# A change to a kernel

A Trainium2 kernel in raw Bass. Each change is traced through the code before it is run; then its result is given, and at the end why.

## The inputs

From the reference program:

~~~python
D_MODEL = 1024
BATCH = 1
SEQ = 512
DEPTH = 2
CHUNK = 64
Q_BLOCK = 128
RMS_EPS = 1e-6
ROPE_THETA = 500000.0
MLA_ROPE_THETA = 10000.0
MACARON_WEIGHT = 0.5
N_MOD = 9
D_FF = 2816
FOX_HEADS = 8
FOX_HD = 64
FOX_GATE_BIAS = 3.0
DSA_HEADS = 8
DSA_HD = 64
DSA_ROT = DSA_HD // 4
IDX_HEADS = 4
IDX_HD = 64
IDX_ROT = IDX_HD // 4
DSA_TOPK_MAX = 256
MLA_HEADS = 8
MLA_NOPE = 128
MLA_ROPE = 64
MLA_V = 128
MLA_Q_LORA = 384
MLA_KV_LORA = 256
MLA_DOWN = MLA_Q_LORA + MLA_KV_LORA + MLA_ROPE
HYB_SIZES = (FOX_HEADS * FOX_HD, FOX_HEADS * FOX_HD, FOX_HEADS * FOX_HD, FOX_HEADS,
             DSA_HEADS * DSA_HD, DSA_HEADS * DSA_HD, DSA_HEADS * DSA_HD,
             IDX_HEADS * IDX_HD, IDX_HEADS, IDX_HD)
HYB_IN = sum(HYB_SIZES)
HYB_OUT = FOX_HEADS * FOX_HD + DSA_HEADS * DSA_HD
N_EVEN = (DEPTH + 1) // 2
N_ODD = DEPTH // 2
D_FF_2 = 4 * D_MODEL
EPS = 1e-6
NEG_BIG = -1e30
M_HEADS = 4
M_DIM = D_MODEL // 16
M_WIDTH = M_HEADS * M_DIM
M_CONV = 4
M_CHUNK = 128
def setup_inputs(seed=0):
    out = dict(first_inputs(seed))
    for name, value in second_inputs(seed + 1).items():
        if name != "x":
            out[name + "_2"] = value
    return out
def setup_inputs(seed=0):
    import zlib
    import numpy as np
    out = dict(_drawn_inputs(seed))
    spreads = {}
    factors = {'norm_g': 5.083,
     'fox_b_f': 3.504,
     'mla_q_norm': 8.0,
     'mla_kv_norm': 8.0,
     'mlstm_norm_g_2': 8.0,
     'diff_q_norm_g_2': 7.515,
     'diff_k_norm_g_2': 7.57,
     'diff_subln_g_2': 4.37,
     'hgrn_lb_param_2': 3.283,
     'hgrn_norm_g_2': 8.0}
    for name, (base, spread) in spreads.items():
        noise = np.random.default_rng([zlib.crc32(name.encode()), seed]).standard_normal(out[name].shape)
        drawn = base * np.exp(spread * noise) if base else spread * noise
        out[name] = __import__('jax').numpy.asarray(drawn.astype(out[name].dtype))
    for name, factor in factors.items():
        out[name] = (out[name] * factor).astype(out[name].dtype)
    return out
~~~

## The kernel

This version passes the check below. Parts that the changes do not touch are left out, as marked.

~~~python
import math
from contextlib import ExitStack
import numpy as np
import concourse.bass as bass
from concourse import mybir
F32 = mybir.dt.float32
I32 = mybir.dt.int32
U32 = mybir.dt.uint32
ALU = mybir.AluOpType
ACT = mybir.ActivationFunctionType
AX = mybir.AxisListType
P = 128
T = 512
NB = T // P
D = 1024
DC = D // P
FF = 2816
FC = FF // P
# ... lines 19 to 28 left out
IDX_H = 4
MLA_H = 8
DIFF_H = 4
RING = 4
SLAB = 16 * P
UP0 = 10
N_ADA = DEPTH * N_MOD * D // 256
# ... lines 36 to 46 left out
SMALL = [("norm_g", DEPTH * 3 * DC), ("final_g", DC), ("norm1", DEPTH * DC), ("norm2", DEPTH * DC),
         ("q_norm", 3), ("kv_norm", 2), ("conv", DEPTH * 4 * 4), ("mnorm", DEPTH),
# ... lines 49 to 55 stand in the diff
    done = peel
    if turns >= 2:
        for ch, per in chains:
            ch.enter(per * unroll)
        with eng.Fori(0, turns) as it:
            for ch, _ in chains:
                ch.it = it
            for u in range(unroll):
                body(peel + u, it)
        for ch, _ in chains:
            ch.leave(turns)
        done += turns * unroll
    for r in range(done, n):
        body(r, 0)
class Chain:
    def __init__(self, eng, sem):
        self.eng, self.sem, self.n = eng, sem, 0
        self.it, self.per, self.base = None, 0, 0
    def enter(self, per):
        self.base, self.per = self.n, per
# ... lines 76 to 78 left out
        self.it = None
# ... lines 80 to 83 left out
class Place:
    def __init__(self, eng, sems):
        self.eng, self.sems = eng, sems
        self.slab = self.group = self.ada = 0
        self.norm = self.sq = self.silu = self.tu = self.ur = 0
        self.rope = self.unit = self.prob = self.head = 0
        self.seen = {}
    def got(self, name, n=1):
        self.seen[name] = self.seen.get(name, 0) + n
        self.eng.wait_ge(self.sems(name), self.seen[name])
    def passed(self, name, n=1):
        self.seen[name] = self.seen.get(name, 0) + n
    def groups_taken(self):
        if self.group:
# ... lines 98 to 103 stand in the diff
CQ, CKV, KR, QN, QR, KN, MV = 0, 3, 5, 6, 14, 18, 26
XQ, XK, XO, AQ, AK, HQ, HF, HG, GI, GF, XV, AV, HV, SP = 0, 2, 4, 6, 10, 14, 16, 18, 20, 21, 22, 24, 28, 30
def build(nc, x, small, consts, consts2, pos, adab, w, out):
    with ExitStack() as ctx:
        sems = {}
        def s(name):
            if name not in sems:
                sems[name] = ctx.enter_context(nc.semaphore(name))
            return sems[name]
        def sb(name, shape, dt=F32):
            return ctx.enter_context(nc.sbuf_tensor(name, shape, dt))
        h = sb("h", [P, DC, T])
        u = sb("u", [P, DC, T])
        big = sb("big", [P, 32, T])
        ring = sb("ring", [P, RING, SLAB])
        ada_in = sb("ada_in", [P, 2, DC * 256])
# ... lines 120 to 123 left out
        modb = sb("modb", [P, N_ADA * 2])
        gain = sb("gain", [P, DC])
        gate = sb("gate", [P, DC])
        tmp = sb("tmp", [P, 2, 2 * T])
        rt = sb("rt", [P, T])
        rstd = sb("rstd", [P, T])
        sq = sb("sq", [P, 2, T])
        tabs = sb("tabs", [P, 4, T])
        S = sb("S", [P, 2, T])
        E = sb("E", [P, 4, T])
        ET = sb("ET", [P, 2, T])
        st = sb("st", [P, 64])
# ... lines 136 to 147 stand in the diff
        def gate_row(rows, i):
            return tmpf[rows, i * T:(i + 1) * T] if i < 4 else tabs[rows, i - 4, :]
        def ones_row(rows, n=T):
            return cc("ones", 0, 1)[rows, :].to_broadcast([rows.stop - rows.start, n])
        def sp_(name, a=0, n=1):
            return sm[:, SOFF[name][0] + a:SOFF[name][0] + a + n]
# ... lines 154 to 173 left out
        def beside(pl, name):
            n, _, ada = WIDTH[name]
            return min(n, N_ADA - (UP0 + 1) - pl.ada) if ada else 0
        block = ctx.enter_context(nc.Block())
        @block.sync
# ... lines 179 to 185 stand in the diff
                    sp.wait_ge(s("ada_summed"), at(a - 1, it, RING))
                src = w["ada"][a] if isinstance(it, int) else w["ada"][it * RING + a]
                sp.dma_start(ada_in[:, a % 2, :], src).then_inc(s(f"ada_in{a % 2}"), 16)
# ... lines 189 to 191 left out
            for name, n, width, _ in ORDER:
                n_ada = beside(pl, name)
                if name == consts2_at:
                    sp.wait_ge(s("ada_summed"), N_ADA)
                    sp.dma_start(cst2[:, 0:NCONST2], consts2).then_inc(s("const2_in"), 16)
                def load(k, it):
                    slab = pl.slab + k
                    if slab >= RING:
                        sp.wait_ge(s("lin_done"), at(slab - RING + 1, it, RING))
                    src = w[name][k] if isinstance(it, int) else w[name][it * RING + k]
# ... lines 202 to 208 stand in the diff
            sp.wait_ge(s("lin_taken1"), GROUPS // 2)
            sp.dma_start(out, h[:, :, :]).then_inc(s("out_stored"), 16)
            sp.wait_ge(s("out_stored"), 16)
        @block.tensor
        def _(pe):
            pl = Place(pe, s)
            def mm(o, lhsT, rhs, start=True, stop=True):
                return pe.matmul(o, lhsT=lhsT, rhs=rhs, start=start, stop=stop)
            def ada_sum(a, it):
                pe.wait_ge(s("ada_summed"), at(a + 1, it, RING))
                for f in range(2):
                    last = mm(XB[3][:, f:f + 1], ada_acc[:, f * P:(f + 1) * P], cc("ones", 0, 1))
                last.then_inc(s("ada_col"), 1)
            def linear(name, kind, src, parts=1):
                n, width, _ = WIDTH[name]
                n_ada = beside(pl, name)
                def body(k, it):
                    slab, group = pl.slab + k, pl.group + k // parts
                    slot, p = slab % RING, group % 2
                    per = RING // parts // 2
                    if k % parts == 0 and group >= 2:
                        pe.wait_ge(s(f"lin_taken{p}"), at(group // 2, it, per))
                    pe.wait_ge(s(f"w_in{slot}"), at(16 * (slab // RING + 1), it, 16))
                    r = ring[:, slot, 0:width]
                    if kind == "down":
                        kc = width // P
                        for c in range(kc):
                            last = mm(LP[p][:, 0, :], r[:, blk(c)], src((k % parts) * kc + c),
                                      start=c == 0 and k % parts == 0, stop=c == kc - 1 and k % parts == parts - 1)
                    elif kind == "fm":
                        kc = width // 256
                        for f in range(2):
                            for c in range(kc):
                                last = mm(LP[p][:, f, :], r[:, c * 256 + f * P:c * 256 + f * P + P], src(c),
                                          start=c == 0, stop=c == kc - 1)
                    else:
                        kc = width // 256
                        for b in range(NB):
                            for c in range(kc):
                                last = mm(LPF[p][:, b * 256:(b + 1) * 256], src(c)[:, blk(b)],
                                          r[:, c * 256:(c + 1) * 256], start=c == 0, stop=c == kc - 1)
# ... lines 250 to 256 stand in the diff
            def square_sum(n, weights):
                if pl.norm:
                    pe.wait_ge(s("rt_ready"), pl.norm)
                for c in range(n):
                    pe.wait_ge(s("sq_ready"), pl.sq + c + 1)
                    mm(XB[0][:, :], weights, sq[:, c % 2, :], start=c == 0, stop=c == n - 1)\
# ... lines 263 to 279 stand in the diff
                linear(down, "down", lambda c: big[:, c, :], parts=2)
            def rotate(chunks, weights):
                for i, c in enumerate(chunks):
                    if pl.rope + i >= 2:
                        pe.wait_ge(s("rope_done"), pl.rope + i - 1)
                    mm(XB[1 + (pl.rope + i) % 2][:, :], weights, big[:, c, :]).then_inc(s("rot_done"), 1)
                pl.rope += len(chunks)
            def attention(heads, score, val, hd, maps=1):
                per = P // hd
                n_units = heads * NB
                pl.groups_taken()
# ... lines 291 to 297 stand in the diff
                            k = u0 + n * maps + m
# ... lines 299 to 306 stand in the diff
                        pe.wait_ge(s("probs_done"), k + 1)
                        src = wk[:, 4 + k % 2, :] if maps == 2 else E[:, k % 4, :]
# ... lines 309 to 316 stand in the diff
                            pe.wait_ge(s("o_taken"), g - 1)
                        pe.wait_ge(s("pt_done"), k + 1)
                        o = LP[0][half(hh) if per == 2 else slice(0, P), g % 2, blk(qb)]
                        for b in range(qb + 1):
                            last = mm(o, val(hh, b), ET[:, k % 2, blk(b)], start=b == 0, stop=b == qb)
                        last.then_inc(s("pv_done"), 1)
                pl.unit += n_units * maps
# ... lines 324 to 336 stand in the diff
                last = mm(XB[3][:, 4 * b:4 * b + 4], big[32:36, GT, blk(b)], cc("ident")[32:36, 32:36])
            last.then_inc(s("iw_raw"), 1)
            def fox_score(hh, _, qb, bank):
# ... lines 340 to 348 left out
            for n in range(3 * IDX_H):
                qb, i = n // IDX_H + 1, n % IDX_H
                if n >= 2:
                    pe.wait_ge(s("idx_relu"), n - 1)
                mm(XB[n % 2][:, 0:(qb + 1) * P], big[half(i), IQ + i // 2, blk(qb)],
                   big[half(i), IK, 0:(qb + 1) * P]).then_inc(s("idx_done"), 1)
            pe.wait_ge(s("idx_relu"), 3 * IDX_H)
            def dsa_score(hh, _, qb, bank):
                r = half(hh)
                return mm(bank[:, 0:(qb + 1) * P], big[r, DQ + hh // 2, blk(qb)],
                          big[r, DK + hh // 2, 0:(qb + 1) * P])
            attention(DSA_H, dsa_score, lambda hh, b: dv[:, b, 64 * hh:64 * hh + 64], 64)
            pe.wait_ge(s("o_taken"), pl.head)
# ... lines 362 to 369 stand in the diff
            linear("mlaq", "fm", lambda c: big[:, CQ + c, :])
            linear("mlak", "fm", lambda c: big[:, CKV + c, :])
            linear("mlav", "tm", lambda c: big[:, CKV + c, :])
# ... lines 373 to 378 left out
            attention(MLA_H, mla_score, lambda hh, b: mv[hh // 2][:, b, blk(hh % 2)], P)
            pe.wait_ge(s("o_taken"), pl.head)
# ... lines 381 to 402 stand in the diff
                last.then_inc(s("a_cols"), 1)
                pl.got("conv_silu", 4)
# ... lines 405 to 434 left out
                for cp in range(2):
                    for step in range(10):
                        pl.got("z_ready")
                        for j in range(2):
# ... lines 439 to 452 left out
                            else:
                                for b in range(2):
                                    last = mm(bank[:, b * 256:b * 256 + 256], z[:, blk(b)], z[:, 256:T])
                            last.then_inc(s("level_mm"), 1)
                    pl.got("a_done")
                    for j in range(2):
                        for b in range(NB):
                            v = hv[:, b, 64 * (2 * cp + j):64 * (2 * cp + j) + 64]
                            last = mm(LP[0][half(j), cp, blk(b)], v, wk[:, 2 + j, blk(b)],
                                      start=b == 0, stop=b == NB - 1)
                            if b < NB - 1:
                                o = (0, 384, 640)[b]
                                mm(LP[0][half(j), cp, (b + 1) * P:T], v,
                                   tmp[:, j, o:o + (NB - 1 - b) * P], start=False, stop=False)
                    last.then_inc(s("h_out"), 1)
# ... lines 468 to 475 stand in the diff
        def _(act):
            pl = Place(act, s)
            def f(o, i, fn, **kw):
                return act.activation(o, i, fn, **kw)
            def rms(srcs, size):
                for c, src in enumerate(srcs):
                    if pl.sq + c >= 2:
                        act.wait_ge(s("sq_used"), pl.sq + c - 1)
                    f(sq[:, c % 2, :], src, ACT.Square).then_inc(s("sq_ready"), 1)
                pl.sq += len(srcs)
                act.wait_ge(s("sq_used"), pl.sq)
                if pl.norm:
# ... lines 488 to 516 stand in the diff
                            k = u0 + n * maps + m
                            act.wait_ge(s("smax_done"), k + 1)
                            if maps == 2:
                                if p0 + n >= 2:
                                    act.wait_ge(s("probs_done"), p0 + n - 1)
                            elif p0 + n >= 4:
                                act.wait_ge(s("transposed"), p0 + n - 3)
# ... lines 524 to 532 stand in the diff
                        f(ET[:, k % 2, 0:W], XB[2 + k % 2][:, 0:W], ACT.Copy).then_inc(s("pt_done"), 1)
                pl.unit += n_units * maps
# ... lines 535 to 544 stand in the diff
            def log_sigmoid_parts(row):
                pl.got("gate_abs")
                r = slice(0, row)
                f(gate_row(r, 2), gate_row(r, 2), ACT.Exp, scale=-1.0).then_inc(s("scalar_chain"), 1)
                pl.got("scalar_chain")
                f(gate_row(r, 2), gate_row(r, 2), ACT.Ln, bias=1.0).then_inc(s("gate_ln"), 1)
            log_sigmoid_parts(8)
            attention(FOX_H, 0.125, 64)
            for n in range(3 * IDX_H):
# ... lines 554 to 556 left out
                W = (n // IDX_H + 2) * P
# ... lines 558 to 564 stand in the diff
            pl.groups_taken()
            rms([big[:, CQ + c, :] for c in range(3)], 384)
            rms([big[:, CKV + c, :] for c in range(2)], 256)
            skip("mlaq")
            skip("mlak")
# ... lines 570 to 576 stand in the diff
            pl.got("lb_shifted")
            f(st[:, 22:26], st[:, 18:22], ACT.Exp).then_inc(s("lb_exp"), 1)
# ... lines 579 to 597 stand in the diff
                for c in range(2):
# ... lines 599 to 601 left out
                f(gate_row(slice(0, 4), 6), gate_row(slice(0, 4), 6), ACT.Exp, scale=-1.0).then_inc(s("em_rows"), 1)
                for n in range(4 * NB):
                    hh, b = divmod(n, NB)
                    pl.got("g_diag")
                    bias = tokw[:, 4 * b + hh:4 * b + hh + 1]
                    last = f(E[:, n % 4, 0:P], wk[:, 2 + n % 2, 0:P], ACT.Exp, bias=bias)
                    if b < NB - 1:
                        last = f(E[:, n % 4, P:T - b * P], wk[:, hh % 2, (b + 1) * P:T], ACT.Exp, bias=bias)
# ... lines 610 to 613 left out
                for cp in range(2):
                    f(big[:, HQ + cp, :], big[:, HQ + cp, :], ACT.Silu)
                    f(big[:, HG + cp, :], big[:, HG + cp, :], ACT.Silu)
                    f(wk[:, 4, :], big[:, HF + cp, :], ACT.Sigmoid, scale=-1.0).then_inc(s("scalar_chain"), 1)
# ... lines 618 to 621 left out
                    for step in range(1, 10):
# ... lines 623 to 625 left out
                        f(S[:, step % 2, :], wk[:, step % 2, :], ACT.Exp).then_inc(s("ex_ready"), 1)
# ... lines 627 to 633 stand in the diff
                    p = (g0 + k) % 2
                    f(tmp[:, p, :], LPF[p], ACT.Relu).then_inc(s("silu_done"), 1)
                slab_loop(act, 16, relu)
                skip(f"up{l}")
                skip(f"down{l}", 2)
# ... lines 639 to 646 stand in the diff
                    gp.tensor_scalar(u[:, c, :], u[:, c, :], mod[:, m:m + 1], None, ALU.add)\
                        .then_inc(s("u_ready"), 1)
                pl.tu += DC
            def turn(chunks, t):
                for i, c in enumerate(chunks):
                    k = pl.rope + i
                    if k >= 2:
                        gp.wait_ge(s("rope_done"), k - 1)
                    gp.wait_ge(s("rot_done"), k + 1)
                    gp.tensor_tensor(S[:, k % 2, :], big[:, c, :], t, ALU.mult).then_inc(s("rope_cos"), 1)
                pl.rope += len(chunks)
            gp.wait_ge(s("const_in"), 80)
# ... lines 659 to 663 left out
            shift(1, 1)
# ... lines 665 to 671 stand in the diff
                    for step in range(10):
                        k = (l * 2 + cp) * 10 + step
                        if step == 0:
                            gp.nop().then_inc(s("z_ready"), 1)
# ... lines 676 to 678 left out
                        if k >= 2:
                            gp.wait_ge(s("level_mm"), 2 * (k - 1))
                        z, e, kk, q = (t.rearrange("p (j i b) -> p j i b", i=2, b=b) for t in
                                       (E[:, step % 2, :], S[:, step % 2, :], big[:, SP + cp, :], big[:, HQ + cp, :]))
# ... lines 683 to 688 stand in the diff
            link = Chain(dve, s("vector_chain"))
            tt, ts, stt = dve.tensor_tensor, dve.tensor_scalar, dve.scalar_tensor_tensor
            def ada_acc_(a, it):
                dve.wait_ge(s(f"ada_in{a % 2}"), at(16 * (a // 2 + 1), it, 16 * RING // 2))
                wv = ada_in[:, a % 2, :]
                link(ts(ada_acc[:, :], wv[:, 0:256], csil[:, 0:1], None, ALU.mult))
                for c in range(1, DC):
                    ins = stt(ada_acc[:, :], wv[:, c * 256:(c + 1) * 256], csil[:, c:c + 1], ada_acc[:, :],
                              ALU.mult, ALU.add)
                    if c < DC - 1:
# ... lines 699 to 705 stand in the diff
                    o, b = (t[:, bass.ds(it * 2 * RING + 2 * a, 2)] for t in (mod, modb))
                tt(o, XB[3][:, 0:2], b, ALU.add).then_inc(s("ada_done"), 1)
            def take(name, body, parts=1, chains=()):
                n = WIDTH[name][0]
                n_ada = beside(pl, name)
                def one(k, it):
                    last_slab = pl.slab + (k + 1) * parts
                    dve.wait_ge(s("lin_done"), at(last_slab, it, RING))
                    body(k, it, (pl.group + k) % 2)
                    if n_ada == n or k < n_ada:
                        ada_take(UP0 + pl.ada + k, it)
                        a = UP0 + 1 + pl.ada + k
                        if a < N_ADA or not isinstance(it, int):
# ... lines 719 to 735 stand in the diff
                for c in range(DC):
                    stt(dst[:, c, :], h[:, c, :], gains[:, c:c + 1], rstd[:, :], ALU.mult, ALU.mult)\
                        .then_inc(s("u_scaled"), 1)
# ... lines 739 to 748 left out
            def mod_gate(l, j, weight):
                ada_ready(min(N_ADA, ((l * N_MOD + 3 * j + 3) * DC) // 2))
                link(ts(gate[:, :], mod_vec(l, 3 * j + 2), weight, None, ALU.mult))
            def hidden(k, it, p):
# ... lines 753 to 764 stand in the diff
                    o, g = h[:, at_, :], gate[:, at_]
                    stt(o, LP[p][:, 0:1, :], g, o, ALU.mult, ALU.add).then_inc(s(f"lin_taken{p}"), 1)
                take(down, add, parts=2)
            def residual(l, j, name):
                mod_gate(l, j, 1.0)
                def add(k, it, p):
                    for i in range(2):
                        c = 2 * k + i
                        ins = stt(h[:, c, :], LP[p][:, i, :], gate[:, c:c + 1], h[:, c, :], ALU.mult, ALU.add)
                    ins.then_inc(s(f"lin_taken{p}"), 1)
                take(name, add)
            def plain(dst0):
                def body(k, it, p):
# ... lines 778 to 786 left out
            def turn(chunks, t):
                for i, c in enumerate(chunks):
# ... lines 789 to 792 left out
                    tt(big[:, c, :], wk[:, k % 2, :], S[:, k % 2, :], ALU.add).then_inc(s("rope_done"), 1)
                pl.rope += len(chunks)
                dve.wait_ge(s("rope_done"), pl.rope)
            def attention(heads, scale, hd, mask, dst, maps=1, lam=None):
                per = P // hd
                n_units = heads * NB
                u0, p0, h0 = pl.unit, pl.prob, pl.head
# ... lines 800 to 806 stand in the diff
                        for m in range(maps):
# ... lines 808 to 816 left out
                    if 1 <= n <= n_units:
# ... lines 818 to 827 left out
                        else:
                            q0 = u0 + 2 * i
                            link(ts(stat[:, q % 4, 3:4], stat[:, q % 4, 3:4], lam, None, ALU.mult))
                            link(ts(wk[:, 3, 0:W], E[:, 2 * k % 4, 0:W], stat[:, q0 % 4, 3:4], None, ALU.mult))
                            if k >= 2:
# ... lines 833 to 840 stand in the diff
            def log_sigmoid(src, rows, bias):
                link(ts(gate_row(rows, 0), src, bias, None, ALU.add))
                link(ts(gate_row(rows, 1), gate_row(rows, 0), 0.0, None, ALU.min))
                stt(gate_row(rows, 2), gate_row(rows, 0), -1.0, gate_row(rows, 0), ALU.mult, ALU.max).then_inc(s("gate_abs"), 1)
                pl.got("gate_ln")
# ... lines 846 to 877 stand in the diff
            turn(list(range(DQ, DQ + 8)) + [IQ, IQ + 1, IK], tabs[:, 0, :])
# ... lines 879 to 883 left out
            ts(gate_row(r8, 0), gate_row(r8, 1), -8.0, None, ALU.mult).then_inc(s("cum_ready"), 1)
# ... lines 885 to 962 left out
            dve.nop().then_inc(s("lam_dots"), 1)
# ... lines 964 to 968 left out
            for l in range(DEPTH):
                init = 0.8 - 0.6 * math.exp(-0.3 * l)
                scale_in(u, sp_("norm1", l * DC, DC))
# ... lines 972 to 987 stand in the diff
                    y, xx = wk[:, c % 2, :], big[:, XQ + c, :]
                    tap = [sp_("conv", (l * 4 + c) * 4 + i) for i in range(4)]
# ... lines 990 to 1178 left out
    def put(name, v, at=0, rows=P):
# ... lines 1180 to 1198 left out
    W = {"ada": np.concatenate([_fm(a["ada_w"][l]) for l in range(DEPTH)])}
# ... lines 1200 to 1247 left out
    got = r.results[0]["out"]
    return np.ascontiguousarray(got.transpose(1, 0, 2).reshape(D, T).T)[None]
~~~

## The check

Each version is built for the chip and then run in the instruction-level simulator with its race detector on. The run must end, and the outputs must be finite and agree with the reference within bounds. A version can fail by a data race, a semaphore race, a deadlock, NaN or inf, wrong values, a read of memory that it has not written, or a refusal by the build. The simulator fills memory that was never written with NaN and refuses most reads of bytes that still belong to an earlier tile.

## Change 1, to the kernel above

~~~diff
--- before.py
+++ after.py
@@ -49,7 +49,7 @@
          ("qn", DEPTH), ("kn", DEPTH), ("subln", DEPTH), ("lb", DEPTH * 2), ("hnorm", DEPTH),
          ("cond", DC), ("foxb", 1), ("gateb", DEPTH * 2)]
 SOFF, NSMALL = _offsets(SMALL)
-def slab_loop(eng, n, body, chains=(), unroll=RING, peel=0):
+def slab_loop(eng, n, body, chains=(), unroll=RING, peel=2):
     for r in range(peel):
         body(r, 0)
     turns = (n - peel) // unroll
@@ -98,6 +98,10 @@
             self.eng.wait_ge(self.sems("lin_taken0"), (self.group + 1) // 2)
         if self.group > 1:
             self.eng.wait_ge(self.sems("lin_taken1"), self.group // 2)
+    def chunk_final(self, c, per):
+        g = self.group - DC // per + c // per
+        if self.group:
+            self.eng.wait_ge(self.sems(f"lin_taken{g % 2}"), g // 2 + 1)
 def at(value, it, per):
     return value if isinstance(it, int) else it * per + value
 FQ, FK, DQ, DK, IQ, IK, GT, FV, DV, DMASK = 0, 4, 8, 12, 16, 18, 19, 20, 24, 28
@@ -136,12 +140,14 @@
         stat = sb("stat", [P, 4, 4])
         csil = sb("csil", [P, DC])
         wk = sb("wk", [P, 6, T])
+        sqa = wk[:, 3, :]
         tokw = sb("tokw", [P, 4 * NB])
         tmpf = tmp[:, :, :].rearrange("p a b -> p (a b)")
         cst2 = ada_in[:, :, :].rearrange("p a b -> p (a b)")
         LP = [ctx.enter_context(nc.psum_tensor(f"LP{i}", [P, 2, T], F32)) for i in range(2)]
         XB = [ctx.enter_context(nc.psum_tensor(f"XB{i}", [P, T], F32)) for i in range(4)]
         LPF = [t[:, :, :].rearrange("p a b -> p (a b)") for t in LP]
+        rts, rstds = [rt[:, :], wk[:, 4, :]], [rstd[:, :], wk[:, 5, :]]
         def cc(name, a=0, n=None):
             t, (o, wd) = (cst, COFF[name]) if name in COFF else (cst2, COFF2[name])
             return t[:, o + a:o + (wd if n is None else a + n)]
@@ -179,7 +185,7 @@
         def _(sp):
             pl = Place(sp, s)
             for dst, src in ((sm[:, :], small), (cst[:, :], consts), (h[:, :, :], x),
-                             (sq[:, 0, :].bitcast(I32), pos), (modb[:, :], adab)):
+                             (E[:, 0, :].bitcast(I32), pos), (modb[:, :], adab)):
                 sp.dma_start(dst, src).then_inc(s("const_in"), 16)
             def load_ada(a, it):
                 if a >= 2:
@@ -202,7 +208,7 @@
                     sp.dma_start(ring[:, slab % RING, 0:width], src).then_inc(s(f"w_in{slab % RING}"), 16)
                     if n_ada == n or k < n_ada:
                         load_ada(UP0 + 1 + pl.ada + k, it)
-                slab_loop(sp, n, load, peel=4 if pl.slab == 0 else n_ada if n_ada < n else 0)
+                slab_loop(sp, n, load, peel=4 if pl.slab == 0 else n_ada if 0 < n_ada < n else 2)
                 pl.slab += n
                 pl.ada += n_ada
             sp.wait_ge(s("lin_taken0"), GROUPS // 2 + GROUPS % 2)
@@ -250,7 +256,7 @@
                     last.then_inc(s("lin_done"), 1)
                     if n_ada == n or k < n_ada:
                         ada_sum(UP0 + pl.ada + k, it)
-                slab_loop(pe, n, body, peel=4 if pl.slab == 0 else n_ada if n_ada < n else 0)
+                slab_loop(pe, n, body, peel=4 if pl.slab == 0 else n_ada if 0 < n_ada < n else 2)
                 pl.slab += n
                 pl.group += n // parts
                 pl.ada += n_ada
@@ -263,17 +269,34 @@
                         .then_inc(s("sq_used"), 1)
                 pl.sq += n
                 pl.norm += 1
+            def square_sums(n, weights):
+                for i in range(n):
+                    pe.wait_ge(s("rt_ready"), pl.norm - (i > 0))
+                    pe.wait_ge(s("sq_ready"), pl.sq + 1)
+                    mm(XB[i % 2][:, :], weights, sq[:, i % 2, :]).then_inc(s("sq_used"), 1)
+                    pl.sq += 1
+                    pl.norm += 1
+            def total_sum():
+                if pl.norm:
+                    pe.wait_ge(s("rt_ready"), pl.norm)
+                pl.got("squares_summed")
+                mm(XB[0][:, :], cc("ones"), sqa).then_inc(s("total_ready"), 1)
+                pl.norm += 1
             def norm(modulated):
-                square_sum(DC, cc("ones"))
+                total_sum()
+                first = pl.ur if modulated else pl.tu
+                name = "u_ready" if modulated else "u_scaled"
                 pl.tu += DC
-                if modulated:
-                    pl.ur += DC
-                    pe.wait_ge(s("u_ready"), pl.ur)
-                else:
-                    pe.wait_ge(s("u_scaled"), pl.tu)
+                pl.ur += DC if modulated else 0
+                used = set()
+                def src(c):
+                    if c not in used:
+                        used.add(c)
+                        pe.wait_ge(s(name), first + c + 1)
+                    return u[:, c, :]
+                return src
             def ffn(up, down):
-                norm(True)
-                linear(up, "fm", lambda c: u[:, c, :])
+                linear(up, "fm", norm(True))
                 if up == "gu10":
                     ada_sum(N_ADA - 1, 0)
                 pl.groups_taken()
@@ -291,7 +314,7 @@
                 if pl.rope:
                     pe.wait_ge(s("rope_done"), pl.rope)
                 u0, p0, h0 = pl.unit, pl.prob, pl.head
-                for n in range(n_units + 2):
+                for n in range(n_units + 3):
                     if n < n_units:
                         hh, qb = divmod(n, NB)
                         for m in range(maps):
@@ -299,8 +322,8 @@
                             if k >= 2:
                                 pe.wait_ge(s("smax_done"), k - 1)
                             score(hh, m, qb, XB[k % 2]).then_inc(s("scores_done"), 1)
-                    if 0 <= n - 1 < n_units:
-                        i, qb = n - 1, (n - 1) % NB
+                    if 0 <= n - 2 < n_units:
+                        i, qb = n - 2, (n - 2) % NB
                         k = p0 + i
                         if k >= 2:
                             pe.wait_ge(s("pt_done"), k - 1)
@@ -309,8 +332,8 @@
                         for b in range(qb + 1):
                             last = pe.transpose(XB[2 + k % 2][:, blk(b)], src[:, blk(b)], cc("ident"))
                         last.then_inc(s("transposed"), 1)
-                    if n >= 2:
-                        i = n - 2
+                    if n >= 3:
+                        i = n - 3
                         hh, qb = divmod(i, NB)
                         k, g = p0 + i, h0 + hh // per
                         if i % (per * NB) == 0 and g >= 2:
@@ -324,13 +347,18 @@
                 pl.prob += n_units
                 pl.head += heads // per
             pe.wait_ge(s("const_in"), 80)
+            pe.wait_ge(s("cond_ready"), 1)
             for a in range(UP0):
+                pe.wait_ge(s(f"ada_in{a % 2}"), 16 * (a // 2 + 1))
                 if a:
                     pe.wait_ge(s("ada_done"), a)
-                ada_sum(a, 0)
+                for f in range(2):
+                    for c in range(DC):
+                        last = mm(XB[3][:, f:f + 1], ada_in[:, a % 2, c * 256 + f * P:c * 256 + f * P + P],
+                                  csil[:, c:c + 1], start=c == 0, stop=c == DC - 1)
+                last.then_inc(s("ada_summed"), 1)
             ffn("gu00", "dn00")
-            norm(True)
-            linear("hyb", "fm", lambda c: u[:, c, :])
+            linear("hyb", "fm", norm(True))
             linear("hybv", "tm", lambda c: u[:, c, :])
             rotate(list(range(DQ, DQ + 8)) + [IQ, IQ + 1, IK], cc("rot16"))
             for b in range(NB):
@@ -362,8 +390,7 @@
             linear("hybo", "fm", lambda c: u[:, c, :])
             ffn("gu01", "dn01")
             ffn("gu10", "dn10")
-            norm(True)
-            linear("mlad", "fm", lambda c: u[:, c, :])
+            linear("mlad", "fm", norm(True))
             square_sum(3, cc("ones"))
             square_sum(2, cc("ones"))
             pl.got("latent_ready", 2)
@@ -381,22 +408,19 @@
             linear("mlao", "fm", lambda c: u[:, c, :])
             ffn("gu11", "dn11")
             pe.wait_ge(s("const2_in"), 16)
-            square_sum(DC, cc("ones"))
+            total_sum()
             pl.tu += DC
             for l in range(DEPTH):
-                norm(False)
-                linear(f"in{l}", "fm", lambda c: u[:, c, :])
+                linear(f"in{l}", "fm", norm(False))
                 linear(f"inv{l}", "tm", lambda c: u[:, c, :])
-                for i in range(8):
-                    square_sum(1, cc("blk64"))
+                square_sums(8, cc("blk64"))
                 pl.got("qk_normed", 8)
                 rotate(range(AQ, AQ + 8), cc("rot16"))
                 def diff_score(hh, m, qb, bank):
                     return mm(bank[:, 0:(qb + 1) * P], big[half(m), AQ + hh, blk(qb)],
                               big[half(m), AK + hh, 0:(qb + 1) * P])
                 attention(DIFF_H, diff_score, lambda hh, b: av[:, b, blk(hh)], P, maps=2)
-                for i in range(DIFF_H):
-                    square_sum(1, cc("ones"))
+                square_sums(DIFF_H, cc("ones"))
                 pl.got("gates_rows")
                 for b in range(NB):
                     last = mm(XB[3][:, 4 * b:4 * b + 4], gate_row(slice(0, 4), 3)[:, blk(b)], cc("ident")[0:4, 0:4])
@@ -468,8 +492,7 @@
                     square_sum(1, cc("blk64"))
                 pl.got("mix_ready")
                 linear(f"wo{l}", "fm", lambda c: u[:, c, :])
-                norm(False)
-                linear(f"up{l}", "fm", lambda c: u[:, c, :])
+                linear(f"up{l}", "fm", norm(False))
                 pl.groups_taken()
                 linear(f"down{l}", "down", lambda c: big[:, c, :], parts=2)
         @block.scalar
@@ -488,29 +511,55 @@
                     act.wait_ge(s("rstd_ready"), pl.norm)
                 f(rt[:, :], XB[0][:, :], ACT.Sqrt, scale=1.0 / size, bias=cc("eps")).then_inc(s("rt_ready"), 1)
                 pl.norm += 1
-            def hrms():
-                pl.groups_taken()
-                rms([h[:, c, :] for c in range(DC)], D)
+            def rms_each(srcs, size):
+                n = len(srcs)
+                for i in range(n + 1):
+                    if i < n:
+                        if pl.sq + i >= 2:
+                            act.wait_ge(s("sq_used"), pl.sq + i - 1)
+                        f(sq[:, i % 2, :], srcs[i], ACT.Square).then_inc(s("sq_ready"), 1)
+                    if i:
+                        j = i - 1
+                        act.wait_ge(s("sq_used"), pl.sq + j + 1)
+                        act.wait_ge(s("rstd_ready"), pl.norm - (j > 0))
+                        f(rts[j % 2], XB[j % 2][:, :], ACT.Sqrt, scale=1.0 / size, bias=cc("eps"))\
+                            .then_inc(s("rt_ready"), 1)
+                        pl.norm += 1
+                pl.sq += n
+            def hrms(per=1):
+                if pl.norm:
+                    act.wait_ge(s("total_ready"), pl.seen.get("total_ready", 0))
+                for c in range(DC):
+                    pl.chunk_final(c, per)
+                    if c >= 3:
+                        act.wait_ge(s("sq_added"), pl.seen.get("sq_added", 0) + c - 2)
+                    f(sq[:, c % 2, :] if c else sqa, h[:, c, :], ACT.Square).then_inc(s("h_squared"), 1)
+                pl.passed("sq_added", DC - 1)
+                pl.got("total_ready")
+                if pl.norm:
+                    act.wait_ge(s("rstd_ready"), pl.norm)
+                f(rt[:, :], XB[0][:, :], ACT.Sqrt, scale=1.0 / D, bias=cc("eps")).then_inc(s("rt_ready"), 1)
+                pl.norm += 1
             def skip(name, parts=1):
                 n = WIDTH[name][0]
                 pl.slab += n
                 pl.group += n // parts
-            def ffn(up, down):
-                hrms()
+            def ffn(up, down, per=1):
+                hrms(per)
                 silu0 = pl.slab
                 def body(k, it):
                     act.wait_ge(s("lin_done"), at(silu0 + k + 1, it, RING))
                     p = (pl.group + k) % 2
                     f(tmp[:, p, 0:T], LP[p][:, 0, :], ACT.Silu).then_inc(s("silu_done"), 1)
                 n_ada = beside(pl, up)
-                slab_loop(act, FC, body, peel=4 if pl.slab == 0 else n_ada if 0 < n_ada < FC else 0)
+                slab_loop(act, FC, body, peel=4 if pl.slab == 0 else n_ada if 0 < n_ada < FC else 2)
                 pl.ada += n_ada
                 skip(up)
                 skip(down, 2)
             def attention(heads, scale, hd, maps=1):
                 n_units = heads * NB
                 u0, p0 = pl.unit, pl.prob
-                for n in range(n_units + 1):
+                for n in range(n_units + 2):
                     if n < n_units:
                         W = (n % NB + 1) * P
                         for m in range(maps):
@@ -524,9 +573,9 @@
                             e = (2 * (p0 + n) + m) % 4 if maps == 2 else (p0 + n) % 4
                             f(E[:, e, 0:W], S[:, k % 2, 0:W], ACT.Exp, scale=scale, bias=stat[:, k % 4, 0:1],
                               accum_out=stat[:, k % 4, 1:2]).then_inc(s("exp_done"), 1)
-                    if n:
-                        k = p0 + n - 1
-                        W = ((n - 1) % NB + 1) * P
+                    if n >= 2:
+                        k = p0 + n - 2
+                        W = ((n - 2) % NB + 1) * P
                         act.wait_ge(s("transposed"), k + 1)
                         if k >= 2:
                             act.wait_ge(s("pv_done"), k - 1)
@@ -535,10 +584,10 @@
                 pl.prob += n_units
             act.wait_ge(s("const_in"), 80)
             f(csil[:, :], sp_("cond", 0, DC), ACT.Silu).then_inc(s("cond_ready"), 1)
+            ffn("gu00", "dn00")
             for i in range(4):
                 pl.got("ang_ready")
                 f(tabs[:, i, :], wk[:, 4 + i % 2, :], ACT.Sin).then_inc(s("tab_ready"), 1)
-            ffn("gu00", "dn00")
             hrms()
             skip("hyb")
             skip("hybv")
@@ -558,7 +607,7 @@
                 f(S[:, n % 2, 0:W], XB[n % 2][:, 0:W], ACT.Relu, scale=0.125).then_inc(s("idx_relu"), 1)
             attention(DSA_H, 0.125, 64)
             skip("hybo")
-            ffn("gu01", "dn01")
+            ffn("gu01", "dn01", 2)
             ffn("gu10", "dn10")
             hrms()
             skip("mlad")
@@ -570,7 +619,7 @@
             skip("mlav")
             attention(MLA_H, 192.0 ** -0.5, P)
             skip("mlao")
-            ffn("gu11", "dn11")
+            ffn("gu11", "dn11", 2)
             hrms()
             pl.tu += DC
             act.wait_ge(s("u_scaled"), 7 * DC)
@@ -579,19 +628,14 @@
             pl.got("lam_dots")
             f(st[:, 46:50], st[:, 42:46], ACT.Exp).then_inc(s("lam_exp"), 1)
             for l in range(DEPTH):
-                if l == 0:
-                    rms([h[:, c, :] for c in range(DC)], D)
-                else:
-                    hrms()
+                hrms()
                 skip(f"in{l}")
                 skip(f"inv{l}")
                 pl.groups_taken()
-                for c in range(8):
-                    rms([big[:, AQ + c, :]], 64)
+                rms_each([big[:, AQ + c, :] for c in range(8)], 64)
                 attention(DIFF_H, 0.125, P, maps=2)
                 act.wait_ge(s("o_taken"), 4 + 4 + 8 + 4 * (l + 1))
-                for c in range(DIFF_H):
-                    rms([u[:, 2 + c, :]], P)
+                rms_each([u[:, 2 + c, :] for c in range(DIFF_H)], P)
                 for c in range(4):
                     pl.got("conv_raw")
                     f(big[:, XQ + c, :], wk[:, c % 2, :], ACT.Silu).then_inc(s("conv_silu"), 1)
@@ -627,7 +671,7 @@
                     pl.got("h_mix")
                     rms([u[:, 6 + cp, :]], 64)
                 skip(f"wo{l}")
-                hrms()
+                hrms(2)
                 g0, s0 = pl.group, pl.slab
                 def relu(k, it):
                     act.wait_ge(s("lin_done"), at(s0 + k + 1, it, RING))
@@ -639,8 +683,16 @@
         @block.gpsimd
         def _(gp):
             pl = Place(gp, s)
-            norms = [0]
+            def squares():
+                h0 = pl.seen.get("h_squared", 0)
+                for c in range(1, DC):
+                    gp.wait_ge(s("h_squared"), h0 + c + 1)
+                    gp.tensor_tensor(sqa, sqa, sq[:, c % 2, :], ALU.add).then_inc(s("sq_added"), 1)
+                    pl.got("sq_added")
+                gp.nop().then_inc(s("squares_summed"), 1)
+                pl.passed("h_squared", DC)
             def shift(l, j):
+                squares()
                 for c in range(DC):
                     gp.wait_ge(s("u_scaled"), pl.tu + c + 1)
                     m = (l * N_MOD + 3 * j) * DC + c
@@ -665,7 +717,9 @@
             turn([KR] + list(range(QR, QR + 4)), tabs[:, 3, :])
             shift(1, 2)
             gp.wait_ge(s("const2_in"), 16)
+            squares()
             for l in range(DEPTH):
+                squares()
                 turn(range(AQ, AQ + 8), cc("diff_cos"))
                 for cp in range(2):
                     pl.got("h_kb")
@@ -683,6 +737,7 @@
                         gp.tensor_tensor(z[:, :, 0, :], e[:, :, 0, :], kk[:, :, 0, :], ALU.mult)
                         gp.tensor_tensor(z[:, :, 1, :], e[:, :, 1, :], q[:, :, 1, :], ALU.mult)\
                             .then_inc(s("z_ready"), 1)
+                squares()
         @block.vector
         def _(dve):
             pl = Place(dve, s)
@@ -699,7 +754,10 @@
                         link(ins)
                 ins.then_inc(s("ada_summed"), 1)
             def ada_take(a, it):
-                dve.wait_ge(s("ada_col"), at(a + 1, it, RING))
+                if a < UP0 and isinstance(it, int):
+                    dve.wait_ge(s("ada_summed"), a + 1)
+                else:
+                    dve.wait_ge(s("ada_col"), at(a + 1 - UP0, it, RING))
                 if isinstance(it, int):
                     o, b = mod[:, 2 * a:2 * a + 2], modb[:, 2 * a:2 * a + 2]
                 else:
@@ -719,17 +777,17 @@
                             ada_acc_(a, it)
                 slab_loop(dve, n // parts, one, unroll=RING // parts,
                           chains=[(link, DC - 1)] if n_ada == n else (),
-                          peel=4 if pl.slab == 0 else n_ada if n_ada < n else 0)
+                          peel=4 if pl.slab == 0 else n_ada if 0 < n_ada < n else 2)
                 pl.slab += n
                 pl.group += n // parts
                 pl.ada += n_ada
             def dyn(t, k, it, step, n):
                 a = step * k
                 return slice(a, a + n) if isinstance(it, int) else bass.ds(it * step * RING + a, n)
-            def root():
+            def root(i=0):
                 dve.wait_ge(s("rt_ready"), pl.norm + 1)
                 pl.norm += 1
-                dve.reciprocal(rstd[:, :], rt[:, :]).then_inc(s("rstd_ready"), 1)
+                dve.reciprocal(rstds[i % 2], rts[i % 2]).then_inc(s("rstd_ready"), 1)
                 dve.wait_ge(s("rstd_ready"), pl.norm)
             def scale_in(dst, gains):
                 root()
@@ -753,12 +811,37 @@
                 dve.wait_ge(s("silu_done"), at(pl.silu + k + 1, it, RING))
                 tt(big[:, dyn(big, k, it, 1, 1), :], tmp[:, p, 0:T].unsqueeze(1), LP[p][:, 1:2, :], ALU.mult)\
                     .then_inc(s(f"lin_taken{p}"), 1)
+            def position_tables():
+                C1 = 6.28125
+                C2 = float(np.float32(2 * math.pi - C1).view(np.int32) & ~0xfff and
+                           (np.array(2 * math.pi - C1, np.float32).view(np.int32) & np.int32(~0xfff)).view(np.float32))
+                C3 = 2 * math.pi - C1 - C2
+                MAGIC = 1.5 * 2 ** 23
+                link(dve.tensor_copy(wk[:, 0, :], E[:, 0, :].bitcast(I32)))
+                for i, (freq, quarter) in enumerate((("invf16", 0), ("invf16", 1), ("invf64", 0), ("invf64", 1))):
+                    o = 4 + i % 2
+                    if i >= 2:
+                        dve.wait_ge(s("tab_ready"), i - 1)
+                    link(ts(wk[:, 1, :], wk[:, 0, :], cc(freq), None, ALU.mult))
+                    link(ts(wk[:, 2, :], wk[:, 1, :], 1 / (2 * math.pi), 0.25 * quarter, ALU.mult, ALU.add))
+                    link(ts(wk[:, 2, :], wk[:, 2, :], MAGIC, None, ALU.add))
+                    link(ts(wk[:, 2, :], wk[:, 2, :], MAGIC, None, ALU.subtract))
+                    link(stt(wk[:, 1, :], wk[:, 2, :], -C1, wk[:, 1, :], ALU.mult, ALU.add))
+                    link(stt(wk[:, 1, :], wk[:, 2, :], -C2, wk[:, 1, :], ALU.mult, ALU.add))
+                    link(stt(wk[:, 1, :], wk[:, 2, :], -C3, wk[:, 1, :], ALU.mult, ALU.add))
+                    link(ts(wk[:, 1, :], wk[:, 1, :], math.pi / 2 * quarter, -3.1415925, ALU.add, ALU.max))
+                    ts(wk[:, o, :], wk[:, 1, :], 3.1415925, None, ALU.min).then_inc(s("ang_ready"), 1)
+                    dve.wait_ge(s("ang_ready"), i + 1)
             def ffn(l, j, up, down):
                 mod_in(l, j)
+                if up == "gu00":
+                    ada_acc_(UP0, 0)
                 take(up, hidden)
                 pl.silu += FC
                 if up == "gu10":
                     ada_take(N_ADA - 1, 0)
+                if up == "gu00":
+                    position_tables()
                 mod_gate(l, j, 0.5)
                 def add(k, it, p):
                     at_ = slice(k, k + 1) if isinstance(it, int) else bass.ds(it * (RING // 2) + k, 1)
@@ -800,7 +883,7 @@
                 def out_of(g):
                     dve.wait_ge(s("pv_done"), p0 + (g + 1) * per * NB)
                     dve.tensor_copy(u[:, dst + g, :], LP[0][:, (h0 + g) % 2, :]).then_inc(s("o_taken"), 1)
-                for n in range(n_units + 2):
+                for n in range(n_units + 3):
                     if n < n_units:
                         qb = n % NB
                         W = (qb + 1) * P
@@ -833,8 +916,8 @@
                                 dve.wait_ge(s("transposed"), k - 1)
                             stt(wk[:, 4 + k % 2, 0:W], E[:, (2 * k + 1) % 4, 0:W], stat[:, q % 4, 3:4],
                                 wk[:, 3, 0:W], ALU.mult, ALU.add).then_inc(s("probs_done"), 1)
-                    if n >= 2 and (n - 1) % (per * NB) == 0:
-                        out_of((n - 1) // (per * NB) - 1)
+                    if n >= 3 and (n - 2) % (per * NB) == 0:
+                        out_of((n - 2) // (per * NB) - 1)
                 pl.unit += n_units * maps
                 pl.prob += n_units
                 pl.head += heads // per
@@ -846,32 +929,10 @@
                 link(tt(gate_row(rows, 0), gate_row(rows, 1), gate_row(rows, 2), ALU.subtract))
             dve.wait_ge(s("const_in"), 80)
             dve.wait_ge(s("cond_ready"), 1)
-            ada_acc_(0, 0)
             for a in range(UP0):
                 ada_take(a, 0)
-                ada_acc_(a + 1, 0)
-            C1 = 6.28125
-            C2 = float(np.float32(2 * math.pi - C1).view(np.int32) & ~0xfff and
-                       (np.array(2 * math.pi - C1, np.float32).view(np.int32) & np.int32(~0xfff)).view(np.float32))
-            C3 = 2 * math.pi - C1 - C2
-            MAGIC = 1.5 * 2 ** 23
-            link(dve.tensor_copy(wk[:, 0, :], sq[:, 0, :].bitcast(I32)))
-            for i, (freq, quarter) in enumerate((("invf16", 0), ("invf16", 1), ("invf64", 0), ("invf64", 1))):
-                o = 4 + i % 2
-                if i >= 2:
-                    dve.wait_ge(s("tab_ready"), i - 1)
-                link(ts(wk[:, 1, :], wk[:, 0, :], cc(freq), None, ALU.mult))
-                link(ts(wk[:, 2, :], wk[:, 1, :], 1 / (2 * math.pi), 0.25 * quarter, ALU.mult, ALU.add))
-                link(ts(wk[:, 2, :], wk[:, 2, :], MAGIC, None, ALU.add))
-                link(ts(wk[:, 2, :], wk[:, 2, :], MAGIC, None, ALU.subtract))
-                link(stt(wk[:, 1, :], wk[:, 2, :], -C1, wk[:, 1, :], ALU.mult, ALU.add))
-                link(stt(wk[:, 1, :], wk[:, 2, :], -C2, wk[:, 1, :], ALU.mult, ALU.add))
-                link(stt(wk[:, 1, :], wk[:, 2, :], -C3, wk[:, 1, :], ALU.mult, ALU.add))
-                link(ts(wk[:, 1, :], wk[:, 1, :], math.pi / 2 * quarter, -3.1415925, ALU.add, ALU.max))
-                ts(wk[:, o, :], wk[:, 1, :], 3.1415925, None, ALU.min).then_inc(s("ang_ready"), 1)
-                dve.wait_ge(s("ang_ready"), i + 1)
+            ffn(0, 0, "gu00", "dn00")
             pl.got("tab_ready", 4)
-            ffn(0, 0, "gu00", "dn00")
             mod_in(0, 1)
             take("hyb", plain(0))
             take("hybv", tokens([fv[:, :, 0:256], fv[:, :, 256:512], dv[:, :, 0:256], dv[:, :, 256:512]]))
@@ -972,16 +1033,16 @@
                 take(f"in{l}", plain(0))
                 take(f"inv{l}", tokens([xv[:, :, :], av[:, :, 0:256], av[:, :, 256:512], hv[:, :, :]]))
                 for i in range(8):
-                    root()
-                    stt(big[:, AQ + i, :], big[:, AQ + i, :], sp_("qn" if i < 4 else "kn", l), rstd[:, :],
+                    root(i)
+                    stt(big[:, AQ + i, :], big[:, AQ + i, :], sp_("qn" if i < 4 else "kn", l), rstds[i % 2],
                         ALU.mult, ALU.mult).then_inc(s("qk_normed"), 1)
                     pl.got("qk_normed")
                 turn(range(AQ, AQ + 8), cc("diff_sin"))
                 attention(DIFF_H, 0.125, P, causal, 2, maps=2, lam=st[:, 50 + l:51 + l])
                 link(ts(st[:, 52:53], sp_("subln", l), 1.0 - init, None, ALU.mult))
                 for c in range(DIFF_H):
-                    root()
-                    link(stt(u[:, 2 + c, :], u[:, 2 + c, :], st[:, 52:53], rstd[:, :], ALU.mult, ALU.mult))
+                    root(c)
+                    link(stt(u[:, 2 + c, :], u[:, 2 + c, :], st[:, 52:53], rstds[c % 2], ALU.mult, ALU.mult))
                 for c in range(4):
                     if c >= 2:
                         pl.got("conv_silu")
~~~

### Trace

1. Hunks in order.
- `slab_loop` default `peel=2`; the sp/pe/dve/act callers use `n_ada if 0 < n_ada < n else 2`.
- `chunk_final`: per-chunk wait on `lin_taken0/1`.
- Names: `sqa = wk[:, 3, :]`, `rts[1] = wk[:, 4, :]`, `rstds[1] = wk[:, 5, :]`; positions land in `E[:, 0, :]`.
- PE: `square_sums` (XB[0], XB[1]), `total_sum` (XB[0], `squares_summed`, `total_ready`), lazy `src` waits, attention skew of 3, direct ada matmuls for a < 10.
- ACT: `rms_each`, new `hrms`, copies two units late, Sin moved after `ffn("gu00")`.
- Pool: `squares` (`h_squared`, `sq_added`).
- DVE: `ada_take` waits, `position_tables` moved, `out_of` one trip later, alternating `rstds`.

2. Peeling. Does starting loops at k=2 break a slot or count? For n=22: two peeled, (22-2)//4 = 5 turns, none left. First loop trip is body(2, it); `slab % RING` is fixed under stride 4, and `at(16 * (slab // RING + 1), it, 16)` adds one pass per turn. For a down on PE: n=16, 14//4 = 3 turns plus k=14,15; DVE: n=8, unroll 2, 3 turns. Groups advance two per turn on both, parity is static, and `per`=1 matches. `residual` indexes h by `2 * k` without `it`, but its four groups give turns=0, so it stays unrolled. With n_ada == n, `ada_acc_` links 1+6 = 7 = DC-1 per body, as `chains` declares. The `plain` body is left out; its indexing under a loop cannot be checked.

3. Ada start. `ada_summed` now has two incrementers, PE for a=0..9 and DVE from a=10. Can a wait be met by the wrong one? DVE reaches `ada_acc_(UP0, 0)` only after `ada_take(9)` waited for `ada_summed` 10, so DVE's increments begin at 11. SP's load a waits a-1, freeing slot a%2 after sum a-2. PE waits `ada_in{a%2}` at 16*(a//2+1): a=0 16, a=5 48 on slot 1, a=9 80. The matmul sums over c and partitions together, the same number as before; column f=1's start clears bits only after column 0 is complete. `csil` is guarded by `cond_ready`. `ada_col` restarts at zero: ada_take(10) waits 1, supplied by ada_sum(10), which waits `ada_summed` 11. The lines showing SP's initial loads are left out.
Could gu00 deadlock, since `ada_acc_(UP0, 0)` follows `mod_in`? `mod_in` needs the norm: ACT squares, Pool sums, PE `total_sum`, ACT root. PE is at `total_sum` then, and reaches ada_sum(10) only after slab 0. No cycle.

4. New norm, first pass. ACT writes `sqa` at c=0, sq[1] at c=1, sq[0] at c=2; at c=3 it waits `sq_added` 1, meaning Pool has consumed chunk 1. At c=7 it waits 5, chunk 5 consumed, same slot. Pool at c=1 waits `h_squared` 2, covering both inputs; at c=7, 8. Each add is followed by `pl.got("sq_added")`, so in-place `sqa` is ordered. The nop's increment comes after the wait for the last add, so the warning about nops not signalling completion does not bite. PE waits `squares_summed`, ACT waits `total_ready`. The next pass has base 7, and the previous `total_ready` closes the overwrite of `sqa`.
Count of `squares`: six shifts are implied by u_scaled 7*DC with the final one, then two per layer; Pool's printed calls match (lines 659–663 left out).

5. `chunk_final`. After dn00, group-8+c for c=0..7, each waiting g//2+1 on its own parity, exactly that group's increment. After hybo, mlao and wo, four groups of two chunks: callers pass 2, g = group-4+c//2. After dn11's final norm, the group waits are already met, and the rewritten h is covered by `act.wait_ge(s("u_scaled"), 7 * DC)` before layer 0's `hrms`.

6. Does `sqa` collide with other wk[3] users? Diff attention writes wk[3] and PE reads `wk[:, 2 + j, :]` for `h_out`; the next `hrms(2)` waits on wo's chunk, which comes after both. The preceding `total_ready` leads to u and in{l} before attention begins. `position_tables` uses wk 0, 1, 2, 4, 5 only. Ordered.

7. `rms_each`. At j=1, norm=N+1, ACT waits `rstd_ready` N; at j=2, N+1, so rts[0] has been read. PE at i=2 waits `rt_ready` N+1, so XB[0] has been read; at i=7 XB[1] needs j=5. `sq` slot i waits for i-2. DVE alternates in step, and `qk_normed` or `link` ends each use.
Is wk[4] still attention's probability buffer in the second use? ACT waits `o_taken` for all heads first, which follows every pv and so every transpose. Who guards the next PE writer of XB[1]? After the first use, `pl.got("qk_normed", 8)`; after the second, `pl.got("conv_silu", 4)`, issued by ACT after its roots. Closed.

8. Attention skew. PE trip n: score n, transpose n-2, pv n-3. ACT trip n: exp n, copy n-2. DVE trip n: maximum n, probabilities n-1. At n=5, transpose 3 needs probabilities 3 (DVE trip 4) and the copy of 1 (ACT trip 3); pv 2 needs copy 2 (ACT trip 4). ACT exp 5 with maps=1 needs transpose 1 (PE trip 3); with maps=2, probabilities 3 (DVE trip 4). DVE probabilities 4 with maps=2 need transpose 2 (PE trip 4). All point to earlier trips or earlier work in the trip. `out_of` for unit U runs at n=U+3, when PE does pv U; the last trip n_units+2 covers the last group. LP[0] halves are separate 2 KiB banks, and g+2 waits `o_taken`.

9. Tables. DVE runs `position_tables` after gu00's take, ACT its Sin after all 22 silus, so their waits on each other (`ang_ready`, `tab_ready`) close no cycle. E[0] is untouched until attention. DVE passes `tab_ready` 4 before `mod_in(0, 1)`, and Pool's and DVE's turns follow `rot_done`, downstream of that.

10. Lazy u waits. `src` waits `first + c + 1` while tracing slab 0, which is peeled, so all eight stand outside the loop. pl.tu reaches 7*DC before layer 0, matching DVE.

11. No fault is found. The riskiest new access is the shared accumulator `sqa` in wk[3], closed by `total_ready` on ACT and by `chunk_final` against earlier wk users. Residual doubt lies in the left-out plain bodies and mLSTM lines. The forecast is a pass.

Verdict before the run: it passes the check (chance of passing: 85 in 100).

### Result

The version passed the check.

## Why change 1 passed

A near version was refused by the build:

~~~text
AssertionError: ran out of SBUF while allocating tensor wk (dt.float32[128, 6, 512]); need 12288B, have 11456B (base=217888, top=229344)
  line 1307, in kernel: build(nc, aps["x"], aps["small"], aps["consts"], aps["consts2"], aps["pos"], aps["adab"], w, out)
  line 143, in build: wk = sb("wk", [P, 6, T])
  line 118, in sb: return ctx.enter_context(nc.sbuf_tensor(name, shape, dt))
~~~

From that version to this one:

~~~diff
--- before.py
+++ after.py
@@ -133,5 +133,4 @@
         rstd = sb("rstd", [P, T])
         sq = sb("sq", [P, 2, T])
-        sqa = sb("sqa", [P, T])
         tabs = sb("tabs", [P, 4, T])
         S = sb("S", [P, 2, T])
@@ -142,4 +141,5 @@
         csil = sb("csil", [P, DC])
         wk = sb("wk", [P, 6, T])
+        sqa = wk[:, 3, :]
         tokw = sb("tokw", [P, 4 * NB])
         tmpf = tmp[:, :, :].rearrange("p a b -> p (a b)")
@@ -186,5 +186,5 @@
             pl = Place(sp, s)
             for dst, src in ((sm[:, :], small), (cst[:, :], consts), (h[:, :, :], x),
-                             (sq[:, 0, :].bitcast(I32), pos), (modb[:, :], adab)):
+                             (E[:, 0, :].bitcast(I32), pos), (modb[:, :], adab)):
                 sp.dma_start(dst, src).then_inc(s("const_in"), 16)
             def load_ada(a, it):
@@ -281,5 +281,5 @@
                     pe.wait_ge(s("rt_ready"), pl.norm)
                 pl.got("squares_summed")
-                mm(XB[0][:, :], cc("ones"), sqa[:, :]).then_inc(s("total_ready"), 1)
+                mm(XB[0][:, :], cc("ones"), sqa).then_inc(s("total_ready"), 1)
                 pl.norm += 1
             def norm(modulated):
@@ -534,5 +534,5 @@
                     if c >= 3:
                         act.wait_ge(s("sq_added"), pl.seen.get("sq_added", 0) + c - 2)
-                    f(sq[:, c % 2, :] if c else sqa[:, :], h[:, c, :], ACT.Square).then_inc(s("h_squared"), 1)
+                    f(sq[:, c % 2, :] if c else sqa, h[:, c, :], ACT.Square).then_inc(s("h_squared"), 1)
                 pl.passed("sq_added", DC - 1)
                 pl.got("total_ready")
@@ -688,5 +688,5 @@
                 for c in range(1, DC):
                     gp.wait_ge(s("h_squared"), h0 + c + 1)
-                    gp.tensor_tensor(sqa[:, :], sqa[:, :], sq[:, c % 2, :], ALU.add).then_inc(s("sq_added"), 1)
+                    gp.tensor_tensor(sqa, sqa, sq[:, c % 2, :], ALU.add).then_inc(s("sq_added"), 1)
                     pl.got("sq_added")
                 gp.nop().then_inc(s("squares_summed"), 1)
@@ -818,5 +818,5 @@
                 C3 = 2 * math.pi - C1 - C2
                 MAGIC = 1.5 * 2 ** 23
-                link(dve.tensor_copy(wk[:, 0, :], sq[:, 0, :].bitcast(I32)))
+                link(dve.tensor_copy(wk[:, 0, :], E[:, 0, :].bitcast(I32)))
                 for i, (freq, quarter) in enumerate((("invf16", 0), ("invf16", 1), ("invf64", 0), ("invf64", 1))):
                     o = 4 + i % 2
~~~

SBUF space is where this change could most easily have failed. The near version gave the accumulator its own buffer, `sqa = sb("sqa", [P, T])`: 512 fp32 values, 2048 bytes per partition. Its build stopped at `wk = sb("wk", [P, 6, T])`: 12288 bytes needed, 11456 left, 832 short. Without `sqa`, the base would likely have been 2048 bytes lower, leaving 13504 for `wk`, so 1216 for `tokw` (16 fp32, 64 bytes) and anything later. The rule that decides is the allocator's limit, given by the message. The line that keeps it is `sqa = wk[:, 3, :]`, a view that allocates nothing; `rts` and `rstds` likewise take `wk[:, 4, :]` and `wk[:, 5, :]`.

The alias must then be ordered against the other users of `wk`. `position_tables` writes slots 0, 1, 2, 4 and 5 only, and the pass before it has ended its use of slot 3 through `total_ready`. Pool's adds are serialized by `pl.got("sq_added")`, and the next pass's first write waits for `total_ready`. Positions also moved from `sq[:, 0, :]` to `E[:, 0, :]`, because the first norm now squares into `sq` before the tables are made; E is not written until attention.

On a chip. No chip run of this version is shown, and a pass in the simulator leaves that open.

The trace in hindsight. The forecast was right. Steps 4, 6 and 9 decided it: the accumulator's order, its alias and the late tables. No allocation total was formed; only the alias is named, and the near run shows that a separate 2048-byte buffer does not fit.

Step 4 says "At c=7 it waits 5, chunk 5 consumed, same slot." The wait is c - 2 = 5, and the fifth add does consume chunk 5, so that holds; Step 2 left `plain`'s indexing open, step 3 SP's initial loads and step 4 one `shift` group; the pass settles these for the simulator. Step 6's order against the mLSTM users of `wk` rested partly on left-out lines.

To carry over. When a change adds a scratch buffer to a nearly full SBUF, check the allocation total first; if the buffer becomes a view of an existing one, check every other user of that slice, readers and writers, and every earlier tenant of the buffers moved with it.
